# A change to a kernel

A Trainium2 kernel in raw Bass. Each change is traced through the code before it is run; then its result is given, and at the end why.

## The inputs

From the reference program:

~~~python
D_MODEL = 1024
BATCH = 1
SEQ = 512
DEPTH = 2
GRID_W = 64
CTX_LEN = 256
HEAD_DIM = 64
N_MIXERS = 4
GROUP_HEADS = D_MODEL // (N_MIXERS * HEAD_DIM)
GROUP_WIDTH = GROUP_HEADS * HEAD_DIM
KV_HEADS = GROUP_HEADS // 2
KV_WIDTH = KV_HEADS * HEAD_DIM
Q_BLOCK = 128
WINDOW = 128
ROPE_THETA = 10000.0
GLA_DK = HEAD_DIM // 2
GLA_KW = GROUP_HEADS * GLA_DK
GLA_GATE_RANK = 16
GLA_GATE_TAU = 16.0
GLA_CHUNK = 64
MLSTM_CHUNK = 64
D_FF = 4 * D_MODEL
N_MOD = 6
EPS = 1e-6
NEG = -1e30
IN_SPLITS = (GROUP_WIDTH, KV_WIDTH, KV_WIDTH,
             GROUP_WIDTH, KV_WIDTH, KV_WIDTH,
             GLA_KW, GLA_KW, GROUP_WIDTH, GROUP_WIDTH, 2 * GLA_GATE_RANK,
             GROUP_WIDTH, GROUP_WIDTH, GROUP_WIDTH, GROUP_WIDTH,
             2 * GROUP_HEADS, 2 * GROUP_HEADS)
IN_WIDTH = sum(IN_SPLITS)
kernel_name = 'hybrid_parallel_heads_dit_block'
_drawn_inputs = setup_inputs
def setup_inputs(seed: int = 0) -> dict:
    key = jax.random.key(seed)
    ks = jax.random.split(key, 24)
    f32 = jnp.float32
    nrm = lambda k, shape, s: jax.random.normal(k, shape, f32) * s
    D = D_MODEL
    return {
        'x': nrm(ks[0], (BATCH, SEQ, D), 1.0),
        'c': nrm(ks[1], (BATCH, D), 1.0),
        'ctx': nrm(ks[2], (BATCH, CTX_LEN, D), 1.0),
        'c_ctx': nrm(ks[3], (D,), 1.0),
        'w_mod': nrm(ks[4], (DEPTH, D, N_MOD * D), 0.5 * D ** -0.5),
        'b_mod': nrm(ks[5], (DEPTH, N_MOD * D), 0.02),
        'g_norm1': 1.0 + nrm(ks[6], (DEPTH, D), 0.02),
        'g_norm2': 1.0 + nrm(ks[7], (DEPTH, D), 0.02),
        'w_in': nrm(ks[8], (DEPTH, D, IN_WIDTH), D ** -0.5),
        'g_q_a': 1.0 + nrm(ks[9], (DEPTH, HEAD_DIM), 0.02),
        'g_k_a': 1.0 + nrm(ks[10], (DEPTH, HEAD_DIM), 0.02),
        'g_q_b': 1.0 + nrm(ks[11], (DEPTH, HEAD_DIM), 0.02),
        'g_k_b': 1.0 + nrm(ks[12], (DEPTH, HEAD_DIM), 0.02),
        'sink_b': nrm(ks[13], (DEPTH, GROUP_HEADS), 0.5),
        'w_gla_gate': nrm(ks[14], (DEPTH, 2, GLA_GATE_RANK, GLA_KW), GLA_GATE_RANK ** -0.5),
        'b_gla_gate': nrm(ks[15], (DEPTH, 2, GLA_KW), 0.1),
        'g_gla_out': 1.0 + nrm(ks[16], (DEPTH, HEAD_DIM), 0.02),
        'b_mlstm_i': nrm(ks[17], (DEPTH, 2, GROUP_HEADS), 0.1),
        'b_mlstm_f': 3.0 + nrm(ks[18], (DEPTH, 2, GROUP_HEADS), 0.5),
        'g_mlstm_out': 1.0 + nrm(ks[19], (DEPTH, HEAD_DIM), 0.02),
        'w_out': nrm(ks[20], (DEPTH, D, D), D ** -0.5),
        'w_mlp1': nrm(ks[21], (DEPTH, D, D_FF), D ** -0.5),
        'w_mlp2': nrm(ks[22], (DEPTH, D_FF, D), D_FF ** -0.5),
    }
def setup_inputs(seed=0):
    import zlib
    import numpy as np
    out = dict(_drawn_inputs(seed))
    spreads = {}
    factors = {'g_norm1': 6.718,
     'g_norm2': 4.381,
     'g_q_a': 8.0,
     'g_k_a': 8.0,
     'g_q_b': 8.0,
     'g_k_b': 8.0,
     'sink_b': 8.0,
     'b_gla_gate': 8.0,
     'g_gla_out': 8.0,
     'b_mlstm_i': 64.0,
     'g_mlstm_out': 64.0}
    for name, (base, spread) in spreads.items():
        noise = np.random.default_rng([zlib.crc32(name.encode()), seed]).standard_normal(out[name].shape)
        drawn = base * np.exp(spread * noise) if base else spread * noise
        out[name] = __import__('jax').numpy.asarray(drawn.astype(out[name].dtype))
    for name, factor in factors.items():
        out[name] = (out[name] * factor).astype(out[name].dtype)
    return out
~~~

## The kernel

This version passes the check below. Parts that the changes do not touch are left out, as marked.

~~~python
import numpy as np
import concourse.bass as bass
from concourse import mybir
F32 = mybir.dt.float32
F32R = mybir.dt.float32r
BF16 = mybir.dt.bfloat16
U8 = mybir.dt.uint8
ALU = mybir.AluOpType
ACT = mybir.ActivationFunctionType
AX_X = mybir.AxisListType.X
P = 128
D_MODEL = 1024
SEQ = 512
# ... lines 14 to 18 left out
KD = D_MODEL // P
TILES = T // P
LAT_TILES = SEQ // P
# ... lines 22 to 29 left out
MOD_SLOTS = N_MOD * D_MODEL // WC
IN_SLOTS = 12
OUT_SLOTS = D_MODEL // WC
# ... lines 33 to 44 left out
Q_ROWS = 8
# ... lines 46 to 48 left out
ROWS = M_ROWS + len(ROW_AT)
QW1 = 4
QW2 = 4
Y_PHASES = (1, 2, 5)
FRESH = (0, 1, 2)
# ... lines 54 to 59 stand in the diff
           (6, 0): 0, (6, 1): 1, (7, 0): 2, (7, 1): 3, (8, 0): 4, (8, 1): 5}
GROUPS = [(s, m) for s in range(IN_SLOTS) for m in range(2) if (s, m) != (1, 1)]
VC_SLOT, VD_SLOT, VAB_SLOT, R_SLOT = 2, 5, 9, 10
LEVELS_AT = 22
IN_BANK = (4, 5, 6, 7, 6)
# ... lines 65 to 68 left out
C_IDENT, C_BLOCK, C_SWAP = 0, P, 2 * P
# ... lines 70 to 106 left out
def build(nc, x_in, ctx_in, w_big, w_mod, vecs, consts, gla_gate, rows, out):
    def place(name, off, shape, dt=F32):
        return nc.alloc_sbuf_tensor_at(name, [P] + list(shape), dt, offset=off)
# ... lines 110 to 117 left out
    xT = keep("xT", [KD, T])
# ... lines 119 to 155 left out
    ident = cst[:, C_IDENT:C_IDENT + P]
# ... lines 157 to 164 left out
    RH = cur[0]
    RS = RH + KD * TB
# ... lines 167 to 170 left out
    h_hi = place("h_hi", RH, [KD, T], F32R)
    h_lo = place("h_lo", RS, [KD, T], F32R)
    yT_ab = place("yT_ab", RH, [4, T])
    y_d = place("y_d", RH + 4 * TB, [TILES, 256])
    SLOT = KD * WC * 4
    xin = [place(f"xin{j}", RU + j * D_MODEL * 4, [D_MODEL]) for j in range(TILES)]
    first_at = [RS + j * SLOT for j in range(3)] + [RU + (3 + j) * SLOT for j in range(3)] + [RH, RH + SLOT]
    first_mod = [place(f"first_mod{j}", a, [KD, WC]) for j, a in enumerate(first_at)]
    mod_rows = place("mod_rows", RV + 5 * T * 4, [FIRST_MODS * WC])
# ... lines 180 to 186 stand in the diff
    for i in range(6):
        ft[i] = place(f"ft{i}", RU + i * TB, [T])
    for i in range(6, FEATS):
        ft[i] = place(f"ft{i}", RU + (i + 2) * TB, [T])
# ... lines 191 to 199 left out
    h_mlp = place("h_mlp", RH, [KD, T])
# ... lines 201 to 204 left out
    op_hi = [place(f"op_hi{r}", a, [4, HALF], F32R) for r, a in enumerate(op_at)]
    op_lo = [place(f"op_lo{r}", a + OPB, [4, HALF], F32R) for r, a in enumerate(op_at)]
    op_t = [place(f"op_t{r}", a + OPB, [4, HALF]) for r, a in enumerate(op_at)]
    t2b = place("t2b", RV, [4, HALF])
    row_cm = place("row_cm", RV + 3 * OPB, [D_MODEL])
# ... lines 210 to 257 left out
    cs_row = nc.dram_tensor("cs_row", (1, D_MODEL), F32).ap()
    row_w = raw[1][:].rearrange("p k m -> p (k m)")[:, 0:D_MODEL]
    row_c = raw[1][:].rearrange("p k m -> p (k m)")[:, D_MODEL:2 * D_MODEL]
    op_cache = nc.dram_tensor("op_cache", (7, 2, P, 4 * HALF), F32).ap()
    def bank(b, a=0, n=512):
        return ps[:, b * 512 + a:b * 512 + a + n]
    def heads_of(nt):
        return ps[:, 2048:4096].rearrange("p (h c) -> p h c", h=4)[:, :, 0:nt * P]
    def pair(g, a=0, n=1024):
        return bank(2 * (g % 2), a, n)
    S = {}
    def sem(name):
        if name not in S:
            S[name] = nc.alloc_semaphore(name)
        return S[name]
    def tile_landed(name):
        return sem(f"tile_landed{('11', '12', '21', '22').index(name)}")
    def cols(j, n=1):
        return slice(j * P, (j + n) * P)
# ... lines 277 to 310 left out
    def att_pairs(l):
        js = range(TILES) if l == 0 else range(LAT_TILES)
        return [(m, j, p) for m in range(2) for j in js for p in range(2)]
    def key_span(m, j):
        if j >= LAT_TILES:
# ... lines 316 to 318 left out
        k0, k1 = max(0, j - 1), min(LAT_TILES - 1, j + 1)
        n = k1 - k0 + 1
# ... lines 321 to 324 left out
        if j < LAT_TILES - 1:
            masks.append((m_right, 512 - P))
        return lo, list(range(k0, k1 + 1)) + [4, 5], masks
    MLP_1 = 2 * PROJ
    N_W = MLP_1 + QUARTERS * (QW1 + QW2)
# ... lines 330 to 348 left out
    def evacuated(l, g):
        done = GROUPS[:g + 1]
        n_ft = sum(q in FEAT_OF for q in done)
        if GROUPS[g] in FEAT_OF:
            return sem("ft_ready"), FEATS * l + n_ft
        return sem("vt_ready"), 10 * l + len(done) - n_ft
# ... lines 355 to 364 left out
    with blk:
        @blk.sync
        def _(sp):
# ... lines 368 to 375 left out
            def load_mod(idx, to=raw[1]):
                if mods.term is not None or mods.n > 0:
                    sp.wait_ge(sem("mod_summed"), mods.at(0))
                sp.dma_start(to[:], idx).then_inc(sem("mod_landed"), 16)
# ... lines 380 to 391 left out
            def load_row(i):
# ... lines 393 to 395 left out
                sp.dma_start(row_w, w_mod[MODS_1 + i // 2][:, at:at + D_MODEL]).then_inc(sem("row_landed"), 16)
# ... lines 397 to 419 left out
            for l in range(DEPTH):
# ... lines 421 to 423 left out
                for s in range(IN_SLOTS):
# ... lines 425 to 428 left out
                    for i, q in enumerate(ROW_AT):
# ... lines 430 to 433 left out
                    if s < KEEP_PARTS:
                        ks = slice(s * KD // KEEP_PARTS, (s + 1) * KD // KEEP_PARTS)
                        sp.dma_start(x_keep.rearrange("p (k t) -> p k t", k=KD)[:, ks, :],
                                     xT[:, ks, :]).then_inc(sem("x_kept"), 16)
# ... lines 438 to 441 left out
                sp.dma_start(xT[:], x_keep.rearrange("p (k t) -> p k t", k=KD)).then_inc(sem("x_back"), 16)
# ... lines 443 to 446 left out
                if l == DEPTH - 1:
                    load_w(wslot(d0 + PROJ), MLP_1)
                    load_w(wslot(d0 + PROJ + 1), MLP_1 + 1)
                    with sp.Fori(0, QUARTERS - 1) as i:
                        wts.enter(i, 8)
                        for s in range(2, QW1 + QW2 + 2):
# ... lines 453 to 455 left out
                    for s in range(2, QW1 + QW2):
# ... lines 457 to 471 left out
                sp.dma_start(row_cm[:], cs_row.to_broadcast([P, D_MODEL])).then_inc(sem("row_landed"), 16)
                bigs = Tally()
                bigs.n = slot_done(PROJ - 1)
                def mlp_loads(i, off, first, last):
# ... lines 476 to 483 left out
                    def op_store(P_):
                        sp.wait_ge(sem("op_lo"), 4 + P_)
                        for x, t in enumerate((op_hi, op_lo)):
                            sp.dma_start(op_cache[P_, x].rearrange("p (k t) -> p k t", k=4),
                                         t[buf(P_)][:].bitcast(F32)).then_inc(slot_landed(buf(P_)), 16)
                    def op_load(P_, ahead=0):
                        sp.wait_ge(sem("big_done"), bigs.at(2 * op_user_before(P_) + 2 + 2 * PHASES * ahead))
                        for x, t in enumerate((op_hi, op_lo)):
# ... lines 492 to 532 left out
                    if not last:
# ... lines 534 to 559 left out
                    t.leave(QUARTERS - 2)
                mlp_loads(None, QUARTERS - 1, False, True)
                load_w(wslot(LAYER_SLOTS), PROJ)
                sp.wait_ge(sem("mw_lo"), 2 * PHASES * (QUARTERS - 1) + 26)
                sp.dma_start(row_c, cs_row.to_broadcast([P, D_MODEL])).then_inc(sem("row_landed"), 16)
# ... lines 565 to 575 stand in the diff
                gp.wait_ge(sem("hi_ready"), n)
                for x in range(LOW_PARTS):
                    ks = slice(x * KD // LOW_PARTS, (x + 1) * KD // LOW_PARTS)
                    ins = nc.gpsimd.tensor_tensor(w_lo[r][:, ks, :], raw[raw_r][:, ks, :],
                                                  w_hi[r][:, ks, :].bitcast(F32), ALU.subtract)
# ... lines 581 to 586 left out
            def T_(name):
                return c.setdefault(name, Tally())
# ... lines 589 to 645 left out
        def _(act):
# ... lines 647 to 649 left out
            def T_(name):
                return c.setdefault(name, Tally())
            def split_hi(w, i=None):
# ... lines 653 to 664 left out
                nc.scalar.activation(w_hi[w % 2][:], raw[raw_of(w)][:], ACT.Copy).then_inc(sem("hi_ready"), 1)
# ... lines 666 to 679 left out
            for j in range(TILES):
                act.wait_ge(sem("x_trans"), j + 1)
                nc.scalar.activation(xT[:, :, cols(j)], pair(j).rearrange("p (k t) -> p k t", k=KD),
                                     ACT.Copy).then_inc(sem("x_in"), 1)
            def square(k, n_t, x_total):
                act.wait_ge(sem("x_done"), x_total - KD + k + 1) if x_total else act.wait_ge(sem("x_in"), TILES)
                if k >= 2:
                    act.wait_ge(sem("acc_added"), T_("acc").n + max(1, k - 2))
                nc.scalar.activation(tmp[k % 2][:, 0:n_t], xT[:, k, 0:n_t], ACT.Square).then_inc(sem("sq_ready"), 1)
                if k == KD - 1:
                    T_("acc").add(KD - 1)
            def rstd(at, src):
                act.wait_ge(sem("ms_ready"), T_("ms").add())
                step(nc.scalar.activation(tmp[3][:, at], src, ACT.Ln, bias=eps[:, 0:1], scale=1.0 / D_MODEL))
                nc.scalar.activation(tmp[3][:, at], tmp[3][:, at], ACT.Exp, scale=-0.5).then_inc(sem("rstd_ready"), 1)
            def norm_mlp(l, n_t):
# ... lines 696 to 698 left out
                for th in range(2):
                    at = slice(th * h, (th + 1) * h)
                    step(nc.scalar.activation(tmp[3][:, at], bank(4, th * h, h), ACT.Ln, bias=eps[:, 0:1],
                                              scale=1.0 / D_MODEL))
# ... lines 703 to 711 left out
                def high(k):
                    act.wait_ge(sem("h_mlp"), f0 + k + 1)
                    ins = nc.scalar.activation(op_hi[k // 4][:, k % 4, 0:h], h_mlp[:, k, 0:h], ACT.Copy)
# ... lines 715 to 726 left out
            def norm(l, which, n_t, x_total, split=None):
# ... lines 728 to 739 left out
                for k in range(KD):
# ... lines 741 to 748 left out
                    nc.scalar.activation(h_hi[:, k, 0:n_t], tmp[4 + k % 2][:, 0:n_t],
                                         ACT.Copy).then_inc(sem("h_hi_ready"), 1)
# ... lines 751 to 760 left out
            def gla_step(l, q):
# ... lines 762 to 813 left out
                elif q in (16, 17):
                    d = q - 16
                    act.wait_ge(sem("kt_done"), 2 * l + d + 1)
                    nc.scalar.activation(ktc[d][:], bank(4, 0, T), ACT.Copy).then_inc(sem("ktc_ready"), 1)
# ... lines 818 to 833 left out
                elif LEVELS_AT + 16 <= q < LEVELS_AT + 16 + n // P // 2:
                    for j in (2 * (q - LEVELS_AT - 16), 2 * (q - LEVELS_AT - 16) + 1):
                        act.wait_ge(sem("oc_done"), TILES * l + j + 1)
                        nc.scalar.activation(y_c[:, j, :], bank(4 + j % 4, 0, 256), ACT.Copy).then_inc(sem("yc_ready"), 1)
# ... lines 838 to 889 left out
            def attention(l):
# ... lines 891 to 903 left out
                def evac(u):
# ... lines 905 to 913 left out
                    nc.scalar.activation(probT[u % 2][:, 0:n_lat, :], bank(4, 0, n_lat * P).rearrange(
                        "p (k t) -> p k t", t=P), ACT.Copy).then_inc(sem("ea_ready"), 1)
                    act.wait_ge(sem("trb_done"), T_("trb").add())
                    nc.scalar.activation(probT[u % 2][:, 8:8 + n_lat, :], bank(6, 0, n_lat * P).rearrange(
                        "p (k t) -> p k t", t=P), ACT.Copy).then_inc(sem("eb_ready"), 1)
# ... lines 919 to 937 left out
            def mlstm(l):
                for a, n in ((0, 4), (4, 2)):
                    act.wait_ge(sem("kd_done"), T_("kd").add())
                    nc.scalar.activation(ktd[:, a:a + n, :], pair(a // 4, 0, n * 256).rearrange(
                        "p (j c) -> p j c", j=n), ACT.Copy).then_inc(sem("ktd_ready"), 1)
                for p_ in range(2):
                    for hf in range(2):
                        rr = slice(64 * hf, 64 * hf + 64)
                        nc.scalar.activation(qdb[rr, 2 * p_ + hf, 0:n_q(l)], ft[8 + p_][rr, 0:n_q(l)],
                                             ACT.Copy).then_inc(sem("qdb_ready"), 1)
                k = 0
                for s in range(TILES):
                    for d in range(2):
                        j = ORDER[d][s]
                        if l == DEPTH - 1 and j >= LAT_TILES:
# ... lines 953 to 962 left out
            def finish(l):
                n = n_q(l)
                nj = n // P
                def high(k, src, ready):
                    act.wait_ge(*ready)
                    nc.scalar.activation(yT_hi[:, k, 0:n], src, ACT.Copy).then_inc(sem("y_hi"), 1)
# ... lines 969 to 977 left out
            def plain_quarter(n_t, w0, i, last):
                def hid_high(m):
                    act.wait_ge(sem("sq2_ready"), T_("sq2").add())
                    nc.scalar.activation(hid_hi[:, m, 0:n_t], tmp[2 + m % 2][:, 0:n_t],
                                         ACT.Copy).then_inc(sem("hid_hi_ready"), 1)
                for s in range(QW1 + QW2):
                    for m in range(2):
                        g = 2 * s + m
                        big.add()
                        if s < QW1:
                            act.wait_ge(sem("big_done"), big.at(0))
                            if g >= 2:
                                act.wait_ge(sem("sq2_ready"), T_("sq2").at(0))
                            nc.scalar.activation(tmp[6 + g % 2][:, 0:n_t], pair(g, 0, n_t),
                                                 ACT.Relu).then_inc(sem("relu_done"), 1)
                            if g >= 1:
                                hid_high(g - 1)
                    if s == QW1 - 1:
                        hid_high(2 * QW1 - 1)
                    if not (last and s >= QW1 + QW2 - 2):
                        split_hi(w0 + s + 2, i)
            landed_n, sums, tsum, hev, xd = Tally(), Tally(), Tally(), Tally(), Tally()
            landed_n.n = 16
            def high_w(P_, c_):
# ... lines 1002 to 1010 left out
                nc.scalar.activation(chunk(w_hi[r], c_), src, ACT.Copy).then_inc(sem("mw_hi"), 1)
            def mlp_quarter(l, n_t, first, last, norm_next=False):
                h = n_t // 2
                def high_a(P_):
# ... lines 1015 to 1033 left out
                    nc.scalar.activation(op_hi[buf(P_)][:, :, 0:h], src, ACT.Copy).then_inc(sem("op_hi"), 1)
                def past_sums(P_, c_):
                    nh, th = {0: (0, 0), 1: (0, 0), 2: (1, 1), 3: (0, 1), 4: (1, 1), 5: (0, 1), 6: (1, 0)}.get(P_, (0, 0))
                    at = hid[:, 4 * nh + 2 * c_:4 * nh + 2 * c_ + 2, th * h:(th + 1) * h]
                    if P_ in (0, 2, 3):
                        act.wait_ge(sem("big_done"), big.at(2 * P_ + c_ + 1))
                        nc.scalar.activation(at, banks_of(P_, c_, h), ACT.Copy).then_inc(sem("kept"), 1)
# ... lines 1041 to 1048 left out
                def square_x(P_, c_):
                    nh, th = LAST_OF_X[P_]
                    act.wait_ge(sem("x_done"), xd.at(2 * (P_ - 7) + c_ + 1))
                    added = sum(max(0, q - 1) for q in sq)
                    to = sqt[c_] if sq[th] else sqa[th]
# ... lines 1054 to 1057 left out
                    nc.scalar.activation(to, xT[:, 4 * nh + 2 * c_:4 * nh + 2 * c_ + 2, th * h:(th + 1) * h],
                                         ACT.Square).then_inc(sem("sq_ready"), 1)
                    sq[th] += 1
                for P_ in range(PHASES):
                    if P_ + 1 < PHASES or not last:
                        high_w(P_ + 1, 1)
                    past_sums(P_ - 1, 1)
                    done = 8 if P_ == 10 else P_ - 1
                    if norm_next and P_ != 9 and done in LAST_OF_X:
                        square_x(done, 0)
                        square_x(done, 1)
# ... lines 1069 to 1072 left out
                    if P_ + 2 < PHASES or not last:
# ... lines 1074 to 1083 left out
            for l in range(DEPTH):
# ... lines 1085 to 1109 left out
                if l == DEPTH - 1:
                    norm(l, 2, n_t, x_total, split=MLP_1 + 1)
                    with act.Fori(0, QUARTERS - 1) as i:
                        big.enter(i, 16)
                        T_("sq2").enter(i, 8)
                        plain_quarter(n_t, MLP_1, i, False)
# ... lines 1116 to 1121 stand in the diff
                looped = [(big, 2 * PHASES), (landed_n, 32), (sums, 16), (tsum, 4), (hev, 6), (own, 8), (xd, 14),
                          (T_("hsq"), 8)]
                def counted():
                    for t, per in looped:
                        if t is not own:
# ... lines 1127 to 1141 left out
        def _(dve):
            c = {}
            def T_(name):
                return c.setdefault(name, Tally())
# ... lines 1146 to 1170 left out
            def make_masks():
# ... lines 1172 to 1174 left out
                v.tensor_copy(ident_b[:], ident)
# ... lines 1176 to 1199 left out
            def row_sum(w, c_, m, i=None):
                at = 2 * (MOD_SLOTS * 2 + m)
                to = modall[:, at:at + 1] if i is None else modall[:, bass.ds(i * (2 * Q_ROWS) + at, 1)]
                v.scalar_tensor_tensor(w, w, 1.0, c_, ALU.mult, ALU.mult, accum_out=to).then_inc(sem("row_done"), 1)
# ... lines 1204 to 1226 left out
            def norm(l, which, n_t):
# ... lines 1228 to 1247 left out
                for k in range(KD):
                    if k >= 2:
                        dve.wait_ge(sem("h_full"), T_("hf").n + k - 1)
                    v.tensor_tensor(tmp[k % 2][:, 0:n_t], xT[:, k, 0:n_t], tmp[3][:, 0:n_t],
# ... lines 1252 to 1297 left out
            def gla_step(l, q):
# ... lines 1299 to 1313 left out
                elif q == 13:
# ... lines 1315 to 1317 left out
                    for d in range(2):
                        v.tensor_copy(dex[:, d, :], ends[d])
                        last = v.tensor_tensor(ex[:, d, :].rearrange("p (j t) -> p j t", t=P), bc(ends[d], P),
                                               bb[d][:].rearrange("p (j t) -> p j t", t=P), ALU.subtract)
                    last.then_inc(sem("ex_raw"), 1)
# ... lines 1323 to 1385 left out
            def states(l, s):
# ... lines 1387 to 1389 left out
                for d in range(2):
                    a, b = ORDER[d][s], ORDER[d][s + 1]
                    last = v.scalar_tensor_tensor(snap[:, d, b, :], snap[:, d, a, :], dex[:, d, a:a + 1],
                                                  bank(IN_BANK[s], d * 256, 256), ALU.mult, ALU.add)
                last.then_inc(sem("snap_ready"), 1)
# ... lines 1395 to 1432 left out
            def mlstm_gates(l, part):
# ... lines 1434 to 1446 left out
                elif part == 1:
# ... lines 1448 to 1452 left out
                    for j in range(TILES):
                        f0, f1 = gates[64:68, cols(j)], gates[96:100, cols(j)][:, ::-1]
                        v.tensor_tensor_scan(f0, one, f0, 0.0, ALU.mult, ALU.add)
                        last = v.tensor_tensor_scan(f1, one1, f1, 0.0, ALU.mult, ALU.add)
                    step(last)
                elif part in (2, 3):
                    if part == 2:
                        step(v.tensor_tensor(r1[R, :], gates[R, :], gates[F, :], ALU.subtract))
                    for s in range(TILES // 2 * (part - 2), TILES // 2 * (part - 1)):
                        for d in range(2):
# ... lines 1463 to 1467 left out
                            last = v.tensor_tensor_scan(m_, a_, a_, mp[r, j:j + 1], ALU.max, ALU.max)
                        step(last)
                        if s < TILES - 1:
                            for d in range(2):
# ... lines 1472 to 1475 left out
                                last = v.tensor_tensor(mp[r, jn:jn + 1], gates[f, e:e + 1], gates[r, e:e + 1], ALU.add)
# ... lines 1477 to 1576 left out
            def mlstm(l):
# ... lines 1578 to 1583 left out
                for s in range(TILES):
# ... lines 1585 to 1601 left out
                    for d in range(2):
                        j = ORDER[d][s]
                        if s < TILES - 1:
                            dve.wait_ge(sem("ud_done"), T_("ud").add())
                            for p_ in range(2):
                                last = v.scalar_tensor_tensor(
                                    cst_d[:, d, nxt, p_, :], cst_d[:, d, cur_, p_, :], dcb[:, 2 * d + p_, j:j + 1],
                                    bank(d, p_ * 65, 65), ALU.mult, ALU.add)
                            last.then_inc(sem("state_ready"), 1)
# ... lines 1611 to 1649 left out
            def residual(l, n_t, k, ga):
# ... lines 1651 to 1656 left out
                ins.then_inc(sem("x_done"), 1)
                v_.add()
            def plain_quarter(l, n_t):
                def hid_low(m):
                    dve.wait_ge(sem("hid_hi_ready"), T_("hh2").add())
                    v.tensor_tensor(hid_lo[:, m, 0:n_t], tmp[2 + m % 2][:, 0:n_t],
                                    hid_hi[:, m, 0:n_t].bitcast(F32), ALU.subtract).then_inc(sem("hid_ready"), 1)
                dve.wait_ge(sem("x_done"), T_("xd").at(0))
                for s in range(QW1 + QW2):
                    for m in range(2):
                        g = 2 * s + m
                        if s < QW1:
                            big.add()
                            dve.wait_ge(sem("relu_done"), T_("relu").add())
                            if g >= 2:
                                dve.wait_ge(sem("hid_ready"), T_("hh2").at(0))
                            v.tensor_tensor(tmp[2 + g % 2][:, 0:n_t], tmp[6 + g % 2][:, 0:n_t],
                                            tmp[6 + g % 2][:, 0:n_t], ALU.mult).then_inc(sem("sq2_ready"), 1)
                            if g >= 1:
                                hid_low(g - 1)
                        else:
                            residual(l, n_t, g - 2 * QW1, 40)
                    if s == QW1 - 1:
                        hid_low(2 * QW1 - 1)
            sums, los, his, ophi, tsum, hsq, kept, xd, land = [Tally() for _ in range(9)]
            land.n = 16
            def norm_mlp(l, n_t):
# ... lines 1684 to 1688 left out
                def scaled(th, k):
                    at = slice(th * h, (th + 1) * h)
                    v.tensor_tensor(h_mlp[:, k, at], xT[:, k, at], tmp[3][:, at], ALU.mult).then_inc(sem("t_ready"), 1)
# ... lines 1692 to 1713 left out
            def t_sum(l, n_t, part, n, first):
# ... lines 1715 to 1717 left out
                if n != 2:
                    P_ = 7 * part + {1: 2, 3: 4, 4: 6}[n]
                    to = op_t[buf(P_)][:, :, 0:h]
# ... lines 1721 to 1730 left out
                elif n == 2:
                    dve.wait_ge(sem("t_sum"), tsum.at(t0 + 1))
                    to, a, b = t2b[:, :, 0:h], part_of(src, 1, 1, n_t), op_t[buf(7 * part + 2)][:, :, 0:h]
# ... lines 1734 to 1740 left out
                v.tensor_tensor(to, a, b, ALU.subtract).then_inc(sem("t_sum"), 1)
# ... lines 1742 to 1761 left out
            def mlp_quarter(l, n_t, i, first, last, norm_next=False):
                h = n_t // 2
                mt = modt[l][:].rearrange("p (m c) -> p m c", c=2)
                def evict(P_, c_):
# ... lines 1766 to 1773 left out
                    else:
                        nh, th = {7: (0, 0), 8: (0, 0), 9: (1, 1), 10: (0, 1), 11: (1, 1), 12: (0, 1), 13: (1, 0)}[P_]
                        dve.wait_ge(sem("x_done"), xd.at(2 * (P_ - 7) + c_ - 1))
                        for g in (2 * c_, 2 * c_ + 1):
                            k = 4 * nh + g
                            b = g + (4 if P_ % 7 in Y_PHASES else 0)
                            for c_i, t0, t1_ in x_spans(l, th):
                                ins = v.scalar_tensor_tensor(xT[:, k, t0:t1_], bank(b, t0 - th * h, t1_ - t0),
                                                             mt[:, 40 + k, c_i:c_i + 1], xT[:, k, t0:t1_],
                                                             ALU.mult, ALU.add)
                        ins.then_inc(sem("x_done"), 1)
# ... lines 1785 to 1810 left out
                def row_pair(r):
                    dve.wait_ge(sem("row_landed"), rowl.at(16 * (r + 1)))
                    for x in range(2):
                        m = m_first + 2 * r + x
                        if last:
# ... lines 1816 to 1819 left out
                for P_ in range(PHASES):
                    part, p = P_ // 7, P_ % 7
                    after = P_ + 1 if P_ + 1 < PHASES or not last else None
# ... lines 1823 to 1848 left out
                    if P_ == 6 or P_ == 13 and not last:
# ... lines 1850 to 1873 left out
            for l in range(DEPTH):
# ... lines 1875 to 1901 left out
                if l == DEPTH - 1:
                    norm(l, 2, n_t)
                    looped = [(big, 16), (T_("relu"), 8), (T_("hh2"), 8), (T_("xd"), 8)]
                    with dve.Fori(0, QUARTERS - 1) as i:
                        for t, per in looped:
                            t.enter(i, per)
                        plain_quarter(l, n_t)
                    for t, per in looped:
                        t.leave(QUARTERS - 1)
                    plain_quarter(l, n_t)
# ... lines 1912 to 1914 left out
                xd.n = T_("xd").n
                plain = [(big, 2 * PHASES), (sums, 16), (los, 2 * PHASES), (his, 2 * PHASES), (ophi, 7), (tsum, 4), (hsq, 8),
                         (kept, 6), (xd, 14), (land, 32)]
# ... lines 1918 to 1931 left out
                    mlp_quarter(l, n_t, i, False, False)
                    counted()
                for t, per in looped:
                    t.leave(QUARTERS - 2)
# ... lines 1936 to 1946 stand in the diff
            def T_(name):
                return c.setdefault(name, Tally())
            mm = nc.tensor.matmul
            stage_n = [0]
# ... lines 1951 to 1955 left out
            nc.tensor.transpose(bank(7, P, LV1), vin1[0:LV1, :], ident[0:LV1, 0:LV1])
            nc.tensor.transpose(bank(7, 0, V_ALL), vin[0:V_ALL, :], ident[0:V_ALL, 0:V_ALL]).then_inc(sem("v_trans"), 1)
            for j in range(TILES):
# ... lines 1959 to 1961 left out
                for k in range(KD):
                    ins = nc.tensor.transpose(pair(j, k * P, P), xin[j][:, k * P:(k + 1) * P], ident)
                ins.then_inc(sem("x_trans"), 1)
# ... lines 1965 to 1983 left out
            def mod_columns(to=bank(6, 0, 4)):
# ... lines 1985 to 1987 left out
                for m in range(2):
                    ins = mm(to[:, 2 * m:2 * m + 2], mod_part[:, m * P:(m + 1) * P], row2, start=True, stop=True)
# ... lines 1990 to 1993 left out
            def feature_pair(g, r, mov, n_ts, ready, second_mod=False):
                for k in range(KD):
# ... lines 1996 to 1999 left out
                    for m in range(2):
                        spans = [(0, SEQ)] + ([(SEQ, T)] if n_ts[m] == T else [])
                        for q, (w, hl) in enumerate(passes(r)):
                            for a, b in spans:
                                ins = mm(pair(g + m, a, b - a), w[:, k, m * P:(m + 1) * P], mov[hl][:, k, a:b],
# ... lines 2005 to 2007 left out
            def feature_group(g, r, m, mov, n_t, ready=None, step=None):
                spans = [(0, SEQ)] + ([(SEQ, T)] if n_t == T else [])
                for k in range(KD):
                    if ready is not None:
                        pe.wait_ge(ready[0], ready[1] + k + 1)
                    for q, (w, hl) in enumerate(passes(r)):
                        for a, b in spans:
                            ins = mm(pair(g, a, b - a), w[:, k, m * P:(m + 1) * P], mov[hl][:, k, a:b],
# ... lines 2016 to 2029 left out
            def gate_columns(l, q):
# ... lines 2031 to 2035 left out
                for j in range(TILES):
                    ins = nc.tensor.transpose(bank(4, j * P, P), (r1, r2)[q][:, cols(j)], ident)
# ... lines 2038 to 2046 left out
            def gla_step(l, q):
# ... lines 2048 to 2057 left out
                elif q in (16, 17):
# ... lines 2059 to 2064 left out
                    for j in range(TILES):
                        ins = nc.tensor.transpose(bank(4, j * P, P), ex[:, d, cols(j)], ident)
# ... lines 2067 to 2088 left out
            def inflows(s):
                for d in range(2):
                    j = ORDER[d][s]
                    ins = mm(bank(IN_BANK[s], d * 256, 256), ktc[d][:, cols(j)], vc[:, j, :], start=True, stop=True)
# ... lines 2093 to 2184 left out
            def attention(l):
# ... lines 2186 to 2191 left out
                def scores(u):
# ... lines 2193 to 2208 left out
                    if lo < 512:
                        k0 = keys[0] * P
                        mm(bank(2, lo, 512 - lo), qf[rb, cols(j)], kf[rb, k0:k0 + 512 - lo], start=not masks,
                           stop=True, skip_group_check=bool(masks))
                        ins_a = mm(bank(0, lo, 512 - lo), qf[ra, cols(j)], kf[ra, k0:k0 + 512 - lo],
                                   start=not masks, stop=True, skip_group_check=bool(masks))
                    ins_a.then_inc(sem("sca_done"), 1)
                    mm(bank(3, 0, CTX), qf[rb, cols(j)], kf[rb, SEQ:T], start=True, stop=True).then_inc(
                        sem("scb_done"), 1)
                def transposes(u):
# ... lines 2219 to 2222 left out
                    for t in range(n_lat):
                        ins = nc.tensor.transpose(bank(4, t * P, P), prob[u % 2][:, 0, cols(t)], ident)
                    if n_lat:
                        ins.then_inc(sem("tra_done"), 1)
                    for t in range(2):
                        nc.tensor.transpose(bank(5, t * P, P), prob[u % 2][:, 0, cols(n_lat + t)], ident)
                    pe.wait_ge(sem("exp_done"), e0 + 2 * u + 2)
                    for t in range(2):
                        ins = nc.tensor.transpose(bank(5, (2 + t) * P, P), prob[u % 2][:, 1, cols(n_lat + t)], ident)
                    ins.then_inc(sem("trc_done"), 1)
                    for t in range(n_lat):
                        ins = nc.tensor.transpose(bank(6, t * P, P), prob[u % 2][:, 1, cols(t)], ident)
                    if n_lat:
                        ins.then_inc(sem("trb_done"), 1)
                def values(u):
# ... lines 2238 to 2246 left out
                    for t, kt in enumerate(keys):
# ... lines 2248 to 2253 left out
                    if p == 1:
                        jp = u // 2 % 2
                        pe.wait_ge(sem("rs_ready"), T_("rs").add())
                        for p_ in range(2):
                            for hb in range(2):
                                at = 7 * 512 + 256 + p_ * P
                                ins = mm(ps[64 * hb:64 * hb + 64, at:at + P],
                                         rs[:, jp, 2 * p_ + hb:2 * p_ + hb + 1].to_broadcast([P, 64]), ident,
# ... lines 2262 to 2272 left out
            def mlstm(l):
                for a, n in ((0, 4), (4, 2)):
                    for j in range(a, a + n):
                        for p_ in range(2):
                            ins = nc.tensor.transpose(pair(a // 4, (j - a) * 256 + p_ * P, P),
                                                      ft[10 + p_][:, cols(j)], ident)
# ... lines 2279 to 2283 left out
                for s in range(TILES):
                    cur_ = s % 2
                    outs = [d for d in range(2) if not (l == DEPTH - 1 and ORDER[d][s] >= LAT_TILES)]
                    if s >= 1:
                        pe.wait_ge(sem("state_ready"), st0 + 2 * s)
                    for d in outs:
# ... lines 2290 to 2292 left out
                        for h in range(4):
                            ins = mm(bank(d, h * P, P), sel[:, 4 * d + h:4 * d + h + 1].to_broadcast([P, P]),
                                     ft[12][:, cols(j)], start=False, stop=(h == 3))
# ... lines 2296 to 2298 left out
                        for p_ in range(2):
                            ins = mm(bank(2 + d, p_ * 256, 256), ft[10 + p_][:, cols(j)],
                                     qdb[:, 2 * p_:2 * p_ + 2, cols(j)], start=True, stop=True)
# ... lines 2302 to 2316 left out
                    for d in outs:
# ... lines 2318 to 2323 left out
                        for h in range(4):
                            mm(bank(6 + d, h * 65, 65), qdb[:, h, cols(j)], cst_d[:, d, cur_, h // 2, :],
# ... lines 2326 to 2331 left out
            def turn_out(l, k, y, ready):
# ... lines 2333 to 2336 left out
                for j in range(n_q(l) // P):
                    ins = nc.tensor.transpose(bank(at, j * P, P), y[:, j, (k % 2) * P:(k % 2 + 1) * P], ident)
                ins.then_inc(sem("yt_done"), 1)
            def out_proj(l, n_t):
# ... lines 2341 to 2343 left out
                for s in range(OUT_SLOTS):
                    r = wts.n % 2
                    pe.wait_ge(sem("lo_ready"), wts.add())
                    if s == 0:
                        for k in range(KD):
# ... lines 2349 to 2355 left out
                            for m in range(2):
                                for q, (w, hl) in enumerate(passes(r)):
                                    for a, b in spans:
                                        ins = mm(pair(m, a, b - a), w[:, k, m * P:(m + 1) * P],
# ... lines 2360 to 2363 left out
                        T_("xd").add(2)
# ... lines 2365 to 2367 left out
                    for m in range(2):
                        k = 2 * s + m
                        pe.wait_ge(sem("x_done"), T_("xd").n - 1)
                        feature_group(k, r, m, (yT_hi, yT_lo), n_t)
                        T_("xd").add()
                        if k < OUT_MODS[l] + 2:
# ... lines 2374 to 2380 stand in the diff
                    for m in range(2):
                        g = 2 * s + m
                        if g < 2:
                            if g == 0:
                                pe.wait_ge(sem("x_done"), T_("xd").at(0))
                        elif g < 10:
                            pe.wait_ge(sem("relu_done"), T_("relu").at(g - 9 if s >= QW1 else -1))
                        else:
                            pe.wait_ge(sem("x_done"), T_("xd").at(-1))
                        if s < QW1:
                            if g == 0:
                                feature_pair(0, r, (h_hi, h_lo), (n_t, n_t), (sem("h_ready"), T_("h").n - KD))
                            elif g >= 2:
                                feature_group(g, r, m, (h_hi, h_lo), n_t)
                            T_("relu").add()
                        else:
                            if g == 2 * QW1:
                                feature_group(g, r, m, (hid_hi, hid_lo), n_t, (sem("hid_ready"), T_("hid").at(0)))
                                T_("hid").add(8)
# ... lines 2400 to 2405 stand in the diff
                h = n_t // 2
                p, r, ra = P_ % 7, P_ % 2, buf(P_)
                base = 4 if p in Y_PHASES else 0
                ops = (op_hi[ra], op_lo[ra])
                w3 = ((w_hi[r], 0), (w_hi[r], 1), (w_lo[r], 0))
                def term(g, k):
                    for q, (w, hl) in enumerate(w3):
# ... lines 2413 to 2416 left out
                for c_ in range(2):
# ... lines 2418 to 2420 left out
                    if P_ in (0, 1):
                        pe.wait_ge(sem("x_done"), xd.at((-1, -3)[P_] + c_))
# ... lines 2423 to 2428 left out
                    elif P_ in (9, 11, 13):
                        pe.wait_ge(sem("x_done"), xd.at({9: 2, 11: 6, 13: 8}[P_] + c_ + 1))
# ... lines 2431 to 2444 left out
                    if (P_, c_) == (13, 0):
                        pe.wait_ge(sem("x_done"), xd.at(12))
# ... lines 2447 to 2462 left out
            for l in range(DEPTH):
# ... lines 2464 to 2485 left out
                if l == DEPTH - 1:
                    T_("h").add(KD)
                    looped = [(wts, 8), (T_("relu"), 8), (T_("hid"), 8), (T_("xd"), 8)]
                    with pe.Fori(0, QUARTERS - 1) as i:
                        for t, per in looped:
                            t.enter(i, per)
# ... lines 2492 to 2498 stand in the diff
                plain += [(opl[r], 32 * IN_BUF[r]) for r in range(3)]
                looped = plain + [(mods, Q_MODS), (mods_out, Q_MODS), (copies, Q_MODS)]
                def counted():
                    for t, per in plain:
# ... lines 2503 to 2509 left out
                    for t, per in looped:
                        t.enter(i, per)
                    mlp_quarter(l, n_t, False)
                    counted()
# ... lines 2514 to 2526 stand in the diff
def _mod_slots(w):
    n = 2 * D_MODEL
    rows = w[:, n:].T.reshape(-1, 2, P, D_MODEL).transpose(0, 2, 1, 3)
    return np.concatenate([_slots(w[:, :n]), rows.reshape(-1, P, 2 * D_MODEL)])
def _blocks(w):
    h = D_MODEL // 2
# ... lines 2533 to 2554 left out
def _out_rows():
    pairs = [np.arange(256 * m + 64 * h, 256 * m + 64 * h + 64) for m in range(2) for h in (0, 2, 1, 3)]
    return np.concatenate(pairs + [np.arange(512, D_MODEL)])
def _constants():
# ... lines 2559 to 2584 left out
    for i, h in enumerate(LEVELS):
# ... lines 2586 to 2590 left out
def kernel(**inputs):
# ... lines 2592 to 2596 left out
    for l in range(DEPTH):
        mods.append(_slots(a["w_mod"][l]) if l == 0 else _mod_slots(a["w_mod"][l]))
        w_in = np.zeros((D_MODEL, len(cols_)), a["w_in"].dtype)
# ... lines 2600 to 2602 left out
        for q in range(QUARTERS):
            w = D_MODEL
# ... lines 2605 to 2625 left out
    out = nc.dram_tensor("out", (SEQ, D_MODEL), F32, kind="ExternalOutput").ap()
# ... lines 2627 to 2629 left out
~~~

## The check

Each version is built for the chip and then run in the instruction-level simulator with its race detector on. The run must end, and the outputs must be finite and agree with the reference within bounds. A version can fail by a data race, a semaphore race, a deadlock, NaN or inf, wrong values, a read of memory that it has not written, or a refusal by the build. The simulator fills memory that was never written with NaN and refuses most reads of bytes that still belong to an earlier tile.

## Change 1, to the kernel above

~~~diff
--- before.py
+++ after.py
@@ -54,6 +54,7 @@
 PAST_SUMS = (1, 4, 5)
 LAST_OF_X = {8: (0, 0), 11: (1, 1), 12: (0, 1), 13: (1, 0)}
 PREP_AT = 41
+OUT_PARTS = ((0, 4), (4, 7), (7, 8))
 LOW_PARTS = 4
 KEEP_PARTS = 3
 FEAT_OF = {(0, 0): 6, (0, 1): 7, (1, 0): 12, (3, 0): 10, (3, 1): 11, (4, 0): 8, (4, 1): 9,
@@ -180,7 +181,7 @@
     cload = place("cload", RH + 2 * SLOT, [C_ALL - C_KEEP])
     vin = place("vin", RH + 2 * SLOT + (C_ALL - C_KEEP) * 4, [P])
     vin1 = place("vin1", RH + 2 * SLOT + (C_ALL - C_KEEP) * 4 + P * 4, [P])
-    xout = [place(f"xout{i}", RH + i * 4096, [D_MODEL]) for i in range(2)]
+    xout = place("xout", RH, [LAT_TILES, D_MODEL])
     tmp = [place(f"tmp{i}", RV + i * TB, [T]) for i in range(8)]
     ft = [None] * FEATS
     v_ab = place("v_ab", RU + 6 * TB, [TILES, 256])
@@ -565,11 +566,11 @@
                 load_row(M_ROWS)
                 load_w(wslot(LAYER_SLOTS + 1), PROJ + 1)
                 sp.wait_ge(sem("x_done"), 8 + 14 * QUARTERS)
-            for j in range(LAT_TILES):
-                sp.wait_ge(sem("out_ready"), j + 1)
-                sp.dma_start(out[cols(j), :], xout[j % 2][:]).then_inc(sem(f"out_stored{j % 2}"), 16)
-            for r in range(2):
-                sp.wait_ge(sem(f"out_stored{r}"), 16 * (LAT_TILES // 2))
+            for (done, n), (k0, k1) in zip((("out_ready", 4), ("out_ready", 8), ("out_last", 2)), OUT_PARTS):
+                sp.wait_ge(sem(done), n)
+                sp.dma_start(out.rearrange("(j p) c -> p j c", p=P)[:, :, k0 * P:k1 * P],
+                             xout[:, :, k0 * P:k1 * P]).then_inc(sem("out_stored"), 16)
+            sp.wait_ge(sem("out_stored"), 16 * len(OUT_PARTS))
         @blk.gpsimd
         def _(gp):
             def low(n, r, raw_r=0):
@@ -1116,6 +1117,14 @@
                     big.leave(QUARTERS - 1)
                     T_("sq2").leave(QUARTERS - 1)
                     plain_quarter(n_t, MLP_1 + 8 * (QUARTERS - 1), None, True)
+                    for i, (k0, k1) in enumerate(OUT_PARTS[:2]):
+                        act.wait_ge(sem("x_trans"), TILES + i + 1)
+                        for j in range(LAT_TILES):
+                            nc.scalar.activation(xout[:, j, k0 * P:k1 * P], bank(4 + j, 0, (k1 - k0) * P),
+                                                 ACT.Copy).then_inc(sem("out_ready"), 1)
+                    act.wait_ge(sem("x_trans"), TILES + 3)
+                    nc.scalar.activation(xout[:, 0:2, 7 * P:8 * P], bank(1, 0, 2 * P).rearrange("p (j c) -> p j c", j=2),
+                                         ACT.Copy).then_inc(sem("out_last"), 1)
                     continue
                 norm_mlp(l, n_t)
                 xd.n = x_total
@@ -1936,11 +1945,9 @@
                 mlp_quarter(l, n_t, QUARTERS - 1, False, True, norm_next=True)
                 counted()
                 T_("xd").n = xd.n
-            for j in range(LAT_TILES):
-                dve.wait_ge(sem("x_trans"), TILES + j + 1)
-                if j >= 2:
-                    dve.wait_ge(sem(f"out_stored{j % 2}"), 16 * (j // 2))
-                v.tensor_copy(xout[j % 2][:], pair(j)).then_inc(sem("out_ready"), 1)
+            dve.wait_ge(sem("x_trans"), TILES + 3)
+            v.tensor_copy(xout[:, 2:4, 7 * P:8 * P], bank(3, 0, 2 * P).rearrange("p (j c) -> p j c", j=2)).then_inc(
+                sem("out_last"), 1)
         @blk.tensor
         def _(pe):
             c = {}
@@ -2374,7 +2381,16 @@
                             mod_columns()
                         if k < OUT_MODS[l] + 1:
                             mod_rows_sum()
-            def plain_quarter(n_t):
+            def turn_x(k, done):
+                pe.wait_ge(sem("x_done"), done)
+                if k == 4:
+                    pe.wait_ge(sem("out_ready"), 4)
+                for j in range(LAT_TILES):
+                    to = bank(1 + 2 * (j // 2), j % 2 * P, P) if k == KD - 1 else bank(4 + j, k % 4 * P, P)
+                    ins = nc.tensor.transpose(to, xT[:, k, cols(j)], ident)
+                if k in (3, 6, 7):
+                    ins.then_inc(sem("x_trans"), 1)
+            def plain_quarter(n_t, last=False):
                 for s in range(QW1 + QW2):
                     r = s % 2
                     pe.wait_ge(sem("lo_ready"), wts.add())
@@ -2400,6 +2416,10 @@
                             else:
                                 feature_group(g, r, m, (hid_hi, hid_lo), n_t)
                             T_("xd").add()
+                            if last and g > 2 * QW1:
+                                turn_x(g - 2 * QW1 - 1, T_("xd").n - 1)
+                if last:
+                    turn_x(KD - 1, T_("xd").n)
             wlo, oplo, hev, hsq, kept, xd = [Tally() for _ in range(6)]
             opl = [Tally() for _ in range(3)]
             def product(P_, n_t, first):
@@ -2492,7 +2512,7 @@
                         plain_quarter(n_t)
                     for t, per in looped:
                         t.leave(QUARTERS - 1)
-                    plain_quarter(n_t)
+                    plain_quarter(n_t, True)
                     continue
                 xd.n = T_("xd").n
                 plain = [(wlo, 2 * PHASES), (oplo, 7), (hev, 6), (hsq, 8), (kept, 6), (xd, 14)]
@@ -2514,13 +2534,6 @@
                 for t, per in looped:
                     t.leave(QUARTERS - 1)
                 T_("xd").n = xd.n
-            pe.wait_ge(sem("x_done"), T_("xd").n)
-            for j in range(LAT_TILES):
-                if j >= 2:
-                    pe.wait_ge(sem("out_ready"), j - 1)
-                for k in range(KD):
-                    ins = nc.tensor.transpose(pair(j, k * P, P), xT[:, k, cols(j)], ident)
-                ins.then_inc(sem("x_trans"), 1)
 def _slots(w, widths=WC):
     k, m = w.shape
     return w.reshape(k // P, P, m // widths, widths).transpose(2, 1, 0, 3).reshape(m // widths, P, -1)
~~~

### Trace

1. Hunks in order.
   - Constant `OUT_PARTS = ((0, 4), (4, 7), (7, 8))`.
   - `xout` changes from two 4096-byte tiles to one `[4, 1024]` tile at RH.
   - SP: three strided stores on `out_stored`, gated by `out_ready` 4, `out_ready` 8 and `out_last` 2.
   - ACT: eight copies from banks 4 to 7 and one from bank 1.
   - DVE: the old output loop becomes one copy from bank 3.
   - PE: `turn_x` is added, `plain_quarter` gains `last`, the final call passes True, and the closing transposes are removed.

2. Space and aliasing of `xout`. It takes 4 * 1024 * 4 = 16384 bytes from RH. `h_hi` there takes KD * TB = 8 * 3072 = 24576 bytes, so `xout` ends before RS and leaves `h_lo` alone. Does the new span hit something live? `h_hi` is read by every MLP quarter at `s < QW1`, so no hidden operand can share it during the last quarter. `y_d` starts at RH + 12288 and now lies under `xout`, but its transposes feed `out_proj`, long before on the PE queue.

3. Is `h_hi` still being read when ACT first writes `xout`? ACT waits for `x_trans` at TILES + 1. That increment sits on a transpose of `turn_x(3)`, issued after g = 12, while the last `h_hi` matmul is g = 7. The Trainium skill's TensorE page says matmuls start and complete in program order, so those reads have ended. DVE and GpSimd do not read `h_hi` in that quarter by any printed line; the norm's DVE reads precede the `h_ready` that PE waited for.

4. Counts of `x_done` on PE. Let X be `T_("xd").n` before g = 8.
   - g = 8: n becomes X+1, with no turn, since `g > 2 * QW1` is false.
   - g = 9: n becomes X+2 and `turn_x(0, X+1)` waits for residual k = 0.
   - g = 12: n = X+5, `turn_x(3, X+4)`.
   - g = 15: n = X+8, `turn_x(6, X+7)`; then `turn_x(7, X+8)`.

   Each wait covers exactly its own k. Could n still hold a loop term? `t.leave(QUARTERS - 1)` runs before the final call, and the removed code also used `.n` as a plain number. Each residual adds once per k per quarter, so `xT[:, k]` is final when read, and DVE is then writing another k.

5. Destinations of the transposes. k = 0..3 go to bank 4+j at columns 0, 128, 256, 384. k = 4, 5, 6 go to the same banks at 0, 128, 256. k = 7: j = 0 and 1 go to bank 1 at 0 and 128; j = 2 and 3 to bank 3 at 0 and 128. No write crosses a bank. Do feature groups overlap them? `pair(g)` starts at bank 0 or 2, and with 512 columns the only span is `(0, SEQ)`, one bank. The assignment of `n_t` is in left-out lines; the last layer skips j >= LAT_TILES in the printed mixer loops, which fits 512. Even with 768 columns, k = 7 is written only after `x_done` X+8, when every pair has been evacuated.

6. Who last used banks 4 to 7? The norm's sum is in bank 4 and ACT reads it before `rstd_ready`. DVE's scaling and `h_ready` follow, and PE waits on `h_ready` at g = 0. The attention, mLSTM and `turn_out` readers produce operands that `out_proj` consumes earlier. `mod_columns` uses bank 6; its reader is in left-out lines. No printed line uses these banks during the last MLP.

7. Reuse of banks 4 to 7 at k = 4. PE waits for `out_ready` 4. ACT gives one increment per j for part 0, so 4 means that all four banks have been read. ACT's second batch waits for TILES + 2, placed on k = 6, and PE touches only banks 1 and 3 afterwards. While ACT reads banks 4 to 7 the first time, PE runs g = 13 on bank 2 and DVE reads bank 0 or 2. The PSUM page makes a collision per bank and quadrant; these banks differ. At the end ACT reads bank 1 and DVE bank 3, also apart.

8. Can the `out_ready` wait lock PE? ACT must leave `plain_quarter` first. With `last`, `split_hi` runs up to s = 5, for weight `w0 + 7`. Its slot was used by s = 5, whose groups g = 10 and 11 PE issues well before the g = 13 wait. The load of that weight is issued by SP before SP reaches its output waits, since the output code follows the layer loop. The relu and `hid_high` work ends at s = 3. Thus ACT reaches the `x_trans` wait without anything that PE issues later. PE's k = 3 increment comes before its k = 4 wait. No cycle.

9. DVE. After the last residual it waits for TILES + 3, set by k = 7, which needs `x_done` X+8 from that same residual, already issued ahead on DVE. It holds no PE wait behind it. The removed waits on `out_stored0` and `out_stored1` protected tile reuse; every byte of the new `xout` is written once, so nothing needs them.

10. `x_trans` totals: TILES initially, then increments at k = 3, 6 and 7. Waits at +1, +2 and +3 match in PE order. ACT's earlier waits stop at TILES.

11. Is `out_last` ambiguous, with two engines incrementing it? The sole wait asks for 2, the total, so both copies must finish; no other increment can substitute. `out_stored` is shared by three DMAs in flight, which the DMA page warns of for intermediate values, but its only wait is 48, the sum. `out_ready` is incremented by ACT alone, in order.

12. Contents.
    - Part 0 reads 512 columns of bank 4+j into `xout[:, j, 0:512]`.
    - Part 1 reads 384 columns into 512:896.
    - The last copies read 256 columns viewed as `[P, 2, 128]` into 896:1024 for j 0:2 (ACT) and 2:4 (DVE).

    Banks 1 and 3 were filled by j pairs (0,1) and (2,3), so these match. Every `xout` byte is written before its store. Each fp32 transpose may clear written bits of its bank but not data, and no accumulation follows onto them.

13. Stores. The DRAM view `(j p) c -> p j c` gives `[128, 4, w]`, equal to `xout[:, :, k0*P:k1*P]`; the SBUF side takes its partitions from dim 0 alone. Row j*128+p matches the token in transpose partition p of tile j. Part 1 writes SBUF columns disjoint from those that the first DMA reads.

14. Operands. ACT and DVE read PSUM and write SBUF in fp32. The transposes take fp32 `xT` and `ident`, as the removed ones did. `xout` as a single tile is used nowhere under its old list form in the printed lines.

15. Weighing. No fault was found. The riskiest access is the k = 4 overwrite of banks 4 to 7, closed by `pe.wait_ge(sem("out_ready"), 4)`; next is `xout` over `h_hi`, closed by the `x_trans` wait behind PE's in-order completion. What remains is the two-engine `out_last` and the left-out users of bank 6. The forecast is that the version will pass.

Verdict before the run: it passes the check (chance of passing: 89 in 100).

### Result

The version passed the check.

## Why change 1 passed

A near version failed with a semaphore race:

~~~text
SemaphoreRace: SP (I-752) waits for semaphore $135 out_ready >= 8, which can be met by Activation (I-3188) (incremented it to 5), Activation (I-3189) (incremented it to 6), Activation (I-3190) (incremented it to 7), Activation (I-3191) (incremented it to 8) and also by Activation (I-3188) (incremented it to 5), Activation (I-3189) (incremented it to 6), Activation (I-3190) (incremented it to 7), Activation (I-3191) (incremented it to 8), Activation (I-3193) (incremented it to 10): on hardware the wait may pass after either.
~~~

From that version to this one:

~~~diff
--- before.py
+++ after.py
@@ -567,6 +567,6 @@
                 load_w(wslot(LAYER_SLOTS + 1), PROJ + 1)
                 sp.wait_ge(sem("x_done"), 8 + 14 * QUARTERS)
-            for n, (k0, k1) in zip((4, 8, 10), OUT_PARTS):
-                sp.wait_ge(sem("out_ready"), n)
+            for (done, n), (k0, k1) in zip((("out_ready", 4), ("out_ready", 8), ("out_last", 2)), OUT_PARTS):
+                sp.wait_ge(sem(done), n)
                 sp.dma_start(out.rearrange("(j p) c -> p j c", p=P)[:, :, k0 * P:k1 * P],
                              xout[:, :, k0 * P:k1 * P]).then_inc(sem("out_stored"), 16)
@@ -1125,5 +1125,5 @@
                     act.wait_ge(sem("x_trans"), TILES + 3)
                     nc.scalar.activation(xout[:, 0:2, 7 * P:8 * P], bank(1, 0, 2 * P).rearrange("p (j c) -> p j c", j=2),
-                                         ACT.Copy).then_inc(sem("out_ready"), 1)
+                                         ACT.Copy).then_inc(sem("out_last"), 1)
                     continue
                 norm_mlp(l, n_t)
@@ -1948,5 +1948,5 @@
             dve.wait_ge(sem("x_trans"), TILES + 3)
             v.tensor_copy(xout[:, 2:4, 7 * P:8 * P], bank(3, 0, 2 * P).rearrange("p (j c) -> p j c", j=2)).then_inc(
-                sem("out_ready"), 1)
+                sem("out_last"), 1)
         @blk.tensor
         def _(pe):
~~~

The easiest place to break was the count that gates the stores. Two engines finish the last slice: ACT copies `bank(1, 0, 2 * P)` and DVE copies `bank(3, 0, 2 * P)`. DVE waits only for `x_trans` at `TILES + 3`. PE gives that after `turn_x(KD - 1, T_("xd").n)`, which waits for `x_done` and not for ACT's second batch, the increments 5 to 8 of `out_ready`.

In the near version both last copies incremented `out_ready`. DVE's increment could therefore come before ACT had finished that batch, so `out_ready >= 8` could be met by seven of ACT's eight batch copies plus DVE's one. SP would then store columns 512 to 895 too early. The message names the wait by SP, ACT's increments 5 to 8, and the alternative that includes I-3193 at 10. I-3193 is likely ACT's last copy, and DVE's increment is likely the unlisted 9.

Here `.then_inc(sem("out_last"), 1)` on both engines leaves `out_ready` to ACT alone, whose queue is strict FIFO, so 8 means exactly its eight copies. `out_last` has two unordered increments, but its only wait is for 2, the total. The deciding rule comes from the message: a wait must not be reachable by different sets of increments when those that it does not count are ordered neither after the wait nor after the increments that it counts.

On a chip. No chip run of this version is shown, and a pass in the simulator leaves that open.

The trace in hindsight. Step 11 decided it: `out_ready` is incremented by ACT alone, and `out_last` is waited on only at its total of 2. The near version's message shows that this split is what matters, although step 15 ranked the `k == 4` overwrite and the `xout` overlay as the riskier places. The pass settles, for the checker, the doubt about two engines on `out_last` and the doubt about bank 6. Step 6 rested on left-out lines for bank 6's other readers, and step 5 rested on them for `n_t`, though it also covered 768 columns.

To carry over. When a change splits a final copy between two engines, check each intermediate count on the semaphore they increment: if the second engine's increment is ordered neither after the wait for that count nor after the increments that the wait counts, that wait is not safe on a shared semaphore.
